# A change to a kernel

A Trainium2 kernel in raw Bass for eight cores. Each change is traced through the code before it is run; then its result is given, and at the end why.

## The inputs

From the reference program:

~~~python
D_MODEL = 1024
BATCH = 1
SEQ = 512
DEPTH = 2
Q_BLOCK = 128
SB_HEADS = 8
SB_HEAD_DIM = 64
MLA_HEADS = 8
MLA_NOPE_DIM = 64
MLA_ROPE_DIM = 32
MLA_V_DIM = 64
MLA_Q_RANK = 768
MLA_KV_RANK = 256
ROPE_THETA = 10000.0
CONV_WIDTH = D_MODEL
CONV_K = 3
D_FF = 2816
LN_EPS = 1e-5
RMS_EPS = 1e-6
DEEPNORM_ALPHA = (2 * DEPTH) ** 0.25
DEEPNORM_BETA = (8 * DEPTH) ** -0.25
N_EVEN = (DEPTH + 1) // 2
N_ODD = DEPTH // 2
SB_WIDTH = SB_HEADS * SB_HEAD_DIM
MLA_WIDTH = MLA_HEADS * MLA_V_DIM
MIX_IN_SPLITS = (SB_WIDTH, 2 * SB_WIDTH, 3 * SB_WIDTH,
                 3 * SB_WIDTH + MLA_Q_RANK, 3 * SB_WIDTH + MLA_Q_RANK + MLA_KV_RANK)
MIX_IN_WIDTH = 3 * SB_WIDTH + MLA_Q_RANK + MLA_KV_RANK + MLA_ROPE_DIM
kernel_name = "hybrid_stickbreak_mla_shortconv_macaron"
_drawn_inputs = setup_inputs
def setup_inputs(seed: int = 0) -> dict:
    key = jax.random.key(seed)
    ks = jax.random.split(key, 16)
    n = lambda k, shape: jax.random.normal(k, shape, jnp.float32)
    mix_out_in = SB_WIDTH + MLA_WIDTH
    return {
        "x": n(ks[0], (BATCH, SEQ, D_MODEL)),
        "ln_g": 1.0 + 0.02 * n(ks[1], (DEPTH, 3, D_MODEL)),
        "ln_b": 0.02 * n(ks[2], (DEPTH, 3, D_MODEL)),
        "ffn_w_gate": _dense(ks[3], (DEPTH, 2, D_MODEL, D_FF), D_MODEL),
        "ffn_w_up": _dense(ks[4], (DEPTH, 2, D_MODEL, D_FF), D_MODEL),
        "ffn_w_down": _dense(ks[5], (DEPTH, 2, D_FF, D_MODEL), D_FF, DEEPNORM_BETA),
        "mix_w_in": _dense(ks[6], (N_EVEN, D_MODEL, MIX_IN_WIDTH), D_MODEL),
        "mla_q_norm_g": 1.0 + 0.02 * n(ks[7], (N_EVEN, MLA_Q_RANK)),
        "mla_w_uq": _dense(ks[8], (N_EVEN, MLA_Q_RANK, MLA_HEADS * (MLA_NOPE_DIM + MLA_ROPE_DIM)), MLA_Q_RANK),
        "mla_kv_norm_g": 1.0 + 0.02 * n(ks[9], (N_EVEN, MLA_KV_RANK)),
        "mla_w_ukv": _dense(ks[10], (N_EVEN, MLA_KV_RANK, MLA_HEADS * (MLA_NOPE_DIM + MLA_V_DIM)), MLA_KV_RANK),
        "mix_w_out": _dense(ks[11], (N_EVEN, mix_out_in, D_MODEL), mix_out_in, DEEPNORM_BETA),
        "conv_w_in": _dense(ks[12], (N_ODD, D_MODEL, 3 * CONV_WIDTH), D_MODEL),
        "conv_w": _dense(ks[13], (N_ODD, CONV_K, CONV_WIDTH), CONV_K),
        "conv_w_out": _dense(ks[14], (N_ODD, CONV_WIDTH, D_MODEL), CONV_WIDTH, DEEPNORM_BETA),
    }
def setup_inputs(seed=0):
    import zlib
    import numpy as np
    out = dict(_drawn_inputs(seed))
    spreads = {}
    factors = {'mla_q_norm_g': 8.0, 'mla_kv_norm_g': 8.0}
    for name, (base, spread) in spreads.items():
        noise = np.random.default_rng([zlib.crc32(name.encode()), seed]).standard_normal(out[name].shape)
        drawn = base * np.exp(spread * noise) if base else spread * noise
        out[name] = __import__('jax').numpy.asarray(drawn.astype(out[name].dtype))
    for name, factor in factors.items():
        out[name] = (out[name] * factor).astype(out[name].dtype)
    return out
~~~

## The kernel

This version passes the check below. Parts that the changes do not touch are left out, as marked.

~~~python
from contextlib import ExitStack
import numpy as np
import concourse.bass as bass
from concourse import mybir
F32 = mybir.dt.float32
F32R = mybir.dt.float32r
ALU = mybir.AluOpType
ACT = mybir.ActivationFunctionType
AX = mybir.AxisListType
CORES = 8
P = 128
S = 512
D = 1024
F = 2816
KT = D // P
TT = S // P
FT = F // P
HALF = D // 2
OWN = S // CORES
HALO = 2
R = OWN + HALO
UNIT = 2048
SLOTS = 3
CHUNK = 256
CHUNKS = F // CHUNK
ALPHA = 4.0 ** 0.25
LN_EPS = 1e-5
RMS_EPS = 1e-6
SB_W = 512
HEADS = 8
# ... lines 31 to 40 left out
GROUP = HEADS // 2
# ... lines 42 to 52 left out
U_UKV = U_VSB + 2
# ... lines 54 to 56 left out
U_CONV = U_FFN3 + 3 * CHUNKS
U_COUT = U_CONV + 12
U_FFN4 = U_COUT + 4
UNITS = U_FFN4 + 3 * CHUNKS
WIDTH = [UNIT] * UNITS
for _u in list(range(U_CQ, U_QSB)) + list(range(U_UQ, U_KSB)):
    WIDTH[_u] = 2 * Q_RANK
for _u in range(U_CKV, U_UQ):
    WIDTH[_u] = 4 * CKV
# ... lines 66 to 93 stand in the diff
C_TRI, C_ONES, C_OWN_ROWS, C_REST_COLS, C_TRI_OWN = (C_MIXER + P * n for n in range(5))
C_KEEP = C_MIXER + 5 * P
C_PEN = C_KEEP + TT * R
# ... lines 97 to 100 left out
def ffn_units(base):
    a, b, d = [], [], []
    for i in range(CHUNKS):
        a.append(base + (2 * i if i < 2 else 3 * i - 1))
        b.append(a[i] + 1)
        d.append(base + (3 * i + 4 if i < CHUNKS - 1 else 3 * CHUNKS - 1))
    return a, b, d
POOL_UNITS = {0: [U_CQ + 3, U_QSB + 1], 1: [U_OUT + 2, U_OUT + 3, U_FFN2]}
POOL_LO = [u for units in POOL_UNITS.values() for u in units]
def build_trunk(nc, x, stream, ln_g, ln_b, q_norm_g, kv_norm_g, taps_in, consts, out):
    with ExitStack() as ctx:
        at = [16512]
        def place(name, shape, dt, offset=None):
            size = int(np.prod(shape[1:])) * 4
            if offset is None:
                offset = at[0]
                at[0] += size + -size % 32
# ... lines 118 to 123 stand in the diff
        cst_at = at[0]
        cst = place("cst", [P, C_COLS], F32)
        qg = place("qg", [P, Q_RANK], F32)
# ... lines 127 to 143 left out
        xn = place("xn", [P, TT, D], F32)
        h = place("h", [P, FT, S], F32)
        left_at = at[0]
        left_hi = [place(f"left_hi{s}", [P, 2, S], F32R) for s in range(2)]
        left_lo = [place(f"left_lo{s}", [P, 2, S], F32R) for s in range(2)]
        tail_at = at[0]
        gs = place("gs", [P, 2, S], F32)
        more_left_at = left_at + 8448
        tail_at = more_left_at + 4 * UNIT
        KB = 1024
# ... lines 154 to 173 left out
        more_at = [z0 + 8 * KB * n for n in range(4)] + [spare_at, spare_at + 8 * KB, more_left_at, cst_at + 4 * C_MIXER]
        xo_hi = place("xo_hi", [P, KT, R], F32R, left_at)
        xo_lo = place("xo_lo", [P, KT, R], F32R, left_at + 2112)
        mixT_hi = place("mixT_hi", [P, KT, R], F32R, left_at)
        mixT_lo = place("mixT_lo", [P, KT, R], F32R, left_at + 2112)
        hT_hi = [place(f"hT_hi{n}", [P, 2, R], F32R, left_at + 4224 + 544 * n) for n in range(2)]
        hT_lo = [place(f"hT_lo{n}", [P, 2, R], F32R, left_at + 5312 + 544 * n) for n in range(2)]
        cqT_hi = place("cqT_hi", [P, QK, R], F32R, left_at + 10624)
        cqT_lo = place("cqT_lo", [P, QK, R], F32R, left_at + 12224)
        h_nat = [place(f"h_nat{n}", [P, CHUNK], F32, tail_at + KB * n) for n in range(2)]
        g_nat = place("g_nat", [P, CHUNK], F32, tail_at + 2 * KB)
        u_nat = place("u_nat", [P, SB_W], F32, tail_at)
        c_nat = place("c_nat", [P, SB_W], F32, tail_at + 2 * KB)
# ... lines 187 to 202 stand in the diff
        keep = cst[:, C_KEEP:C_KEEP + TT * R].rearrange("p (t q) -> p t q", t=TT)
        penalty = cst[:, C_PEN:C_PEN + TT * R].rearrange("p (t q) -> p t q", t=TT)
        causal = cst[0:R, C_CAUSAL:C_CAUSAL + S]
# ... lines 206 to 214 left out
        raw_full = [sem(f"raw_full{s}") for s in range(RAW_SLOTS)]
        gb_full = sem("gb_full")
        out_stored = sem("out_stored")
        w_hi_done = sem("w_hi_done")
        w_lo_done = sem("w_lo_done")
        pool_lo_done = sem("pool_lo_done")
        unit_done = sem("unit_done")
        y_done = sem("y_done")
        turned = sem("turned")
        xT_hi_done = sem("xT_hi_done")
        xT_ready = sem("xT_ready")
# ... lines 226 to 280 left out
        mix_hi_done = sem("mix_hi_done")
        mix_ready = sem("mix_ready")
        g_done = sem("g_done")
        ho_done = sem("ho_done")
        ho_turned = sem("ho_turned")
        hT_hi_done = sem("hT_hi_done")
        hT_ready = sem("hT_ready")
        c_copied = sem("c_copied")
# ... lines 289 to 298 stand in the diff
                return y_done, 2 * TT + 2 * n
            return unit_done, u + 1 - sum(last < u for last in STAGE_LAST)
        def lo_done(u):
            if u in POOL_LO:
# ... lines 303 to 309 stand in the diff
        SPARE_BANK = 0
        KSB_BANKS = (2, 3, 7, 6)
        MLA_S_BANKS, MLA_T_BANKS, PV_BANKS = (0, 1), (3, 6), (4, 5)
        CONV_TURN_BANKS = ((3, 6), (7, 0))
        ROWS = {1: R, 2: R, 3: R, 4: OWN, 5: OWN}
# ... lines 315 to 321 stand in the diff
                    more[4]: (q_turned, 1), more[5]: (mla_pv_done, GROUP), more[6]: done(U_UQ + 2),
                    more[7]: (max_ready, HEADS)}
            def load_unit(u):
# ... lines 325 to 335 stand in the diff
                sp.dma_start(xn[:, t, :], x[t * P:(t + 1) * P, :]).then_inc(x_in[t], 16)
            sp.dma_start(ident, consts[:, C_IDENT:C_IDENT + P]).then_inc(ident_in, 16)
            for t in range(TT):
                load_x(t)
            for cut, part in zip(FIRST_CUTS, first_in):
                sp.dma_start(raw[0][:, cut], stream[0, :, cut]).then_inc(part, 16)
            load_unit(1)
            load_unit(2)
            sp.dma_start(cst[:, P:C_COLS], consts[:, P:C_COLS]).then_inc(consts_in, 16)
            sp.dma_start(taps[:], taps_in).then_inc(consts_in, 16)
            for u in range(SLOTS, UNITS):
                load_unit(u)
            for half in range(2):
                cut = slice(half * HALF, (half + 1) * HALF)
                sp.wait_ge(x_done, TT + 2 * 4 + half + 1)
                sp.dma_start(out[:, cut], xn[0:OWN, 0, cut]).then_inc(out_stored, 16)
            sp.wait_ge(out_stored, 32)
        @block.tensor
        def _(pe):
            def product3(dst, left, right, first, last, **more):
                pe.matmul(dst, left[0], right[0], start=first, stop=False, **more)
# ... lines 357 to 366 stand in the diff
                for kt in range(KT):
                    mm = pe.transpose(ps[:, 2 * t + kt // 4, (kt % 4) * P:(kt % 4 + 1) * P],
                                      xn[:, t, kt * P:(kt + 1) * P], ident)
# ... lines 370 to 388 left out
            for i in range(CHUNKS):
                for n, (read, last) in enumerate(((silu_done, silu_done), (h_done, h_done))):
# ... lines 391 to 395 left out
                    hi, lo = words(u, KT)
# ... lines 397 to 406 left out
            def project_down(u, t, half, f, first, last):
                j = u - U_DOWN
                hi, lo = (w[:, f, half * HALF:(half + 1) * HALF] for w in words(u, 2))
# ... lines 410 to 448 left out
            def rank_units(u0, n_units, left, between=None):
                kts = 2 * n_units
                for u in range(u0, u0 + n_units):
                    wait_unit(u)
                    hi, lo = words(u, 2)
# ... lines 454 to 461 left out
            def wide_units(u0, bank, left, halves_ready=None):
                for u in (u0, u0 + 1):
# ... lines 464 to 466 left out
                    hi, lo = words(u, 4)
# ... lines 468 to 534 left out
            def cumulate(g):
                pe.wait_ge(stick_ready, g + 1)
                for i in range(TT):
                    if i == 0:
                        parts = [(0, C_TRI_OWN)] + [(j, C_REST_COLS) for j in range(1, TT)]
                    else:
                        parts = [(0, C_OWN_ROWS), (i, C_TRI)] + [(j, C_ONES) for j in range(i + 1, TT)]
# ... lines 542 to 553 left out
            def values(u, tiles):
                hi, lo = words(u, 4)
# ... lines 556 to 578 left out
            hi, lo = words(U_UKV, 4)
# ... lines 580 to 617 left out
            def out_unit(u0, y, left, u, last):
                wait_unit(u)
                hi, lo = words(u, 2)
                for half in range(2):
                    cut = slice(half * HALF, (half + 1) * HALF)
                    for k in range(2):
                        kt = 2 * (u - u0) + k
                        mm = own_product(y[half], HALF, left(kt), (hi[:, k, cut], lo[:, k, cut]), kt == 0,
                                         last and k == 1)
                    if last:
                        mm.then_inc(y_done, 1)
                if not last:
                    mm.then_inc(unit_done, 1)
# ... lines 631 to 636 left out
            pe.wait_ge(mix_ready, 2)
# ... lines 638 to 640 left out
            pe.wait_ge(mix_ready, 4)
# ... lines 642 to 649 left out
            pe.wait_ge(mix_ready, 6)
            out_unit(U_OUT, Y_BANKS[1], mix_left, U_OUT + 2, False)
            pe.wait_ge(mix_ready, 8)
# ... lines 653 to 660 stand in the diff
                for _ in range(n):
                    pe.matmul(ps[:, SPARE_BANK, 0:P], ident, ident, start=True, stop=True)
# ... lines 663 to 678 stand in the diff
                    pe.wait_ge(ho_done, CHUNKS * nth + i + 1)
                    for f in range(2):
                        mm = pe.transpose(ps[:, 2 + i % 2, f * rows_n:(f + 1) * rows_n],
                                          h_nat[i % 2][0:rows_n, f * P:(f + 1) * P], ident[0:rows_n, 0:rows_n])
                    mm.then_inc(ho_turned, 1)
                def down(i):
                    u, last = d[i], i == CHUNKS - 1
                    wait_unit(u)
                    pe.wait_ge(hT_ready, CHUNKS * nth + i + 1)
                    hi, lo = words(u, 2)
                    for half in range(2):
                        cut = slice(half * HALF, (half + 1) * HALF)
                        for f in range(2):
                            mm = own_product(Y_BANKS[k][half], HALF, h_left(i, f), (hi[:, f, cut], lo[:, f, cut]),
                                             i == 0 and f == 0, last and f == 1)
                        if last:
                            mm.then_inc(y_done, 1)
                    if not last:
                        mm.then_inc(unit_done, 1)
                for i in range(CHUNKS + 1):
                    if i < CHUNKS:
                        if i >= 2:
                            pe.wait_ge(ho_done, CHUNKS * nth + i - 1)
# ... lines 702 to 706 left out
                    if i < CHUNKS:
                        if i == 0:
                            own_ready(k, 1)
# ... lines 710 to 720 stand in the diff
                    mm = pe.matmul(ps[:, bank, m * R:(m + 1) * R], src[0:R, m * P:(m + 1) * P], halo_first,
                                   start=True, stop=True)
                mm.then_inc(ub_turned, 1)
            for j in range(2):
                for n, read in enumerate((c_copied, u_done, b_copied)):
                    if j == 1:
                        pe.wait_ge(read, 1)
                    wide_units(U_CONV + 6 * j + 2 * n, n, xo_left,
                               (lambda half: own_ready(4, half)) if j == n == 0 else None)
                    if j == 1 and n == 0:
# ... lines 731 to 744 stand in the diff
            def step(inst):
# ... lines 746 to 760 stand in the diff
                    act.activation(xT_hi[:, 4 * half:4 * half + 4, t * P:(t + 1) * P],
# ... lines 762 to 778 stand in the diff
                    act.wait_ge(*done(U_DOWN + j - 2))
                act.activation(left_hi[j % 2][:], h[:, 2 * j:2 * j + 2, :], ACT.Copy).then_inc(left_hi_done, 1)
            for t in range(TT):
                turn_hi(t, t)
            for cut, part, signal in zip(FIRST_CUTS, first_in, (first_hi_done, w_hi_done)):
                act.wait_ge(part, 16)
                act.activation(w_hi[0][:, cut], raw[0][:, cut], ACT.Copy).then_inc(signal, 1)
            split_hi(1)
            split_hi(2)
            for i in range(CHUNKS):
                for c in range(2):
                    act.wait_ge(*((half_done, 2 * i + 1) if c == 0 else done(2 * i)))
                    if i >= 1:
                        act.wait_ge(h_done, 2 * (i - 1) + c + 1)
                    act.activation(gs[:, c, :], ps[:, 4 * (i % 2) + c, :], ACT.Silu).then_inc(silu_done, 1)
# ... lines 794 to 888 left out
            def mla_turned_copy(n):
# ... lines 890 to 892 left out
                act.activation(pT[n // PAIR % 2][:, :, n % PAIR, :],
                               ps[:, MLA_T_BANKS[n % 2], 0:TT * R].rearrange("p (t q) -> p t q", t=TT),
                               ACT.Copy).then_inc(pT_copied, 1)
# ... lines 896 to 906 left out
            act.wait_ge(mla_pv_done, GROUP)
# ... lines 908 to 910 left out
            def own_ffn(k, base, nth):
                a, b, d = ffn_units(base)
# ... lines 913 to 971 stand in the diff
                split_hi(u + 1 + SLOTS)
                act.wait_ge(*done(u + 1))
                if j == 1:
                    act.wait_ge(u_done, 1)
                act.activation(c_nat[0:R, :], ps[0:R, 0, :], ACT.Copy).then_inc(c_copied, 1)
                split_hi(u + 2 + SLOTS)
# ... lines 978 to 998 stand in the diff
            def step(inst):
                inst.then_inc(dve_step, 1)
                steps[0] += 1
# ... lines 1002 to 1012 stand in the diff
                    dve.wait_ge(xT_hi_done, 2 * m + half + 1)
                    k4 = slice(4 * half, 4 * half + 4)
                    dve.tensor_tensor(xT_lo[:, k4, t * P:(t + 1) * P],
# ... lines 1016 to 1028 stand in the diff
                return [slice(half * HALF, (half + 1) * HALF) for half in range(2)]
            def norm_stats(n, rows_n, t, banks, scale, stage):
# ... lines 1031 to 1043 stand in the diff
                step(dve.bn_aggr(mean_var[rows_, :], stats[rows_, :, :].rearrange("p a b -> p (a b)")))
                settle()
                dve.tensor_scalar(veps[rows_, :], mean_var[rows_, 1:2], LN_EPS / scale ** 2, None,
                                  ALU.add).then_inc(var_ready, 1)
            def norm_apply(n, rows_n, t, stage):
                rows_ = slice(0, rows_n)
                dve.wait_ge(gb_full, 32 * (stage + 1))
                for cut in halves() if stage else [slice(0, D)]:
# ... lines 1052 to 1055 left out
                    dve.scalar_tensor_tensor(xn[rows_, t, cut], xn[rows_, t, cut], rstd[rows_, :], gb[rows_, 1, cut],
                                             ALU.mult, ALU.add).then_inc(x_done, 1)
            def close_own(k, scale):
                norm_stats(TT + k - 1, ROWS[k], 0, Y_BANKS[k], scale, k)
                norm_apply(TT + k - 1, ROWS[k], 0, k)
            def left_low(j):
                dve.wait_ge(left_hi_done, j + 1)
                dve.tensor_tensor(left_lo[j % 2][:], h[:, 2 * j:2 * j + 2, :], left_hi[j % 2][:],
                                  ALU.subtract).then_inc(left_ready, 1)
# ... lines 1065 to 1103 left out
            def root_mean(col, n_cols, width, scale):
                rows_ = slice(0, R if col == 0 else P)
# ... lines 1106 to 1222 left out
            def mla_norm(n):
# ... lines 1224 to 1227 left out
                dve.tensor_scalar(p, p, p_sum[0:R, n:n + 1], None, ALU.mult).then_inc(p_ready, 1)
# ... lines 1229 to 1238 left out
            mix_pairs_low(GROUP, 1)
            close_own(1, 1.0)
            def own_ffn(k, base, nth):
# ... lines 1242 to 1295 stand in the diff
            turn_own_lo(2, U_FFN3 + 1)
            split_lo(U_FFN3 + 2)
            own_ffn(3, U_FFN3, 1)
            turn_own_lo(3, U_CONV + 1)
            split_lo(U_CONV + 2)
            def conv_half(j):
# ... lines 1302 to 1305 left out
                if j == 1:
                    dve.wait_ge(mix_ready, 8 + 1)
# ... lines 1308 to 1312 left out
                for n in range(1, 3):
                    tap(n, conv_tap)
                    step(dve.tensor_tensor(conv_acc[:], conv_acc[:], conv_tap[:], ALU.add))
# ... lines 1316 to 1327 stand in the diff
                split_lo(u + 1 + SLOTS)
                split_lo(u + 2 + SLOTS)
                dve.wait_ge(c_copied, j + 1)
                dve.wait_ge(*done(u + 3))
                if j == 1:
                    dve.wait_ge(ub_turned, 1)
                dve.tensor_tensor(u_nat[0:R, :], c_nat[0:R, :], ps[0:R, 1, :], ALU.mult).then_inc(u_done, 1)
# ... lines 1335 to 1352 stand in the diff
            pool.dma_start(qg[0:R, :], q_norm_g.partition_broadcast(R)).then_inc(gains_in, 16)
            pool.dma_start(kvg[:], kv_norm_g.partition_broadcast(P)).then_inc(gains_in, 16)
            pool.wait_ge(pool_ready, 1)
            def load_gb(stage, rows_n):
                pool.dma_start(gb[0:rows_n, 0, :], ln_g[stage].partition_broadcast(rows_n)).then_inc(gb_full, 16)
                pool.dma_start(gb[0:rows_n, 1, :], ln_b[stage].partition_broadcast(rows_n)).then_inc(gb_full, 16)
# ... lines 1359 to 1362 left out
                pool.tensor_tensor(rstd[0:rows_n, :], veps[0:rows_n, :], half_neg[0:rows_n, :],
                                   ALU.pow).then_inc(rstd_ready, 1)
            load_gb(0, P)
# ... lines 1366 to 1372 stand in the diff
                    subtract(U_CQ + 3)
                root(t, P)
            subtract(U_QSB + 1)
            for n, (rows_n, cols) in enumerate(((R, slice(0, 1)), (P, slice(1, 1 + TT)))):
                pool.wait_ge(mean_ready, n + 1)
                for c in range(cols.start, cols.stop):
                    inst = pool.tensor_tensor(rms[0:rows_n, c:c + 1], mean_sq[0:rows_n, c:c + 1], half_neg[0:rows_n, :],
# ... lines 1380 to 1384 left out
            for k in range(1, 6):
                if k == 1:
                    pool.wait_ge(*done(U_UKV))
# ... lines 1388 to 1394 left out
    place = core * OWN + np.concatenate([np.arange(OWN), np.arange(-HALO, 0), np.arange(OWN, S - HALO)])
# ... lines 1396 to 1418 left out
def weight_stream(w):
# ... lines 1420 to 1426 left out
    gate, up, down = w["ffn_w_gate"], w["ffn_w_up"], w["ffn_w_down"]
    for i in range(CHUNKS):
        cut = slice(i * CHUNK, (i + 1) * CHUNK)
# ... lines 1430 to 1432 left out
    for base, layer, n in ((U_FFN2, 0, 1), (U_FFN3, 1, 0), (U_FFN4, 1, 1)):
# ... lines 1434 to 1453 left out
    for j in range(2):
        for n, part in enumerate((1, 2, 0)):
            at = part * D + j * SB_W
# ... lines 1457 to 1459 left out
def kernel(**inputs):
# ... lines 1461 to 1473 left out
    for core in range(CORES):
# ... lines 1475 to 1479 left out
    args = [nc.dram_tensor(n, maps[0][n].shape, F32, kind="ExternalInput").ap() for n in order]
    args.append(nc.dram_tensor("trunk_out", (OWN, D), F32, kind="ExternalOutput").ap())
# ... lines 1482 to 1484 left out
~~~

## The check

Each version is built for the chip and then run in the instruction-level simulator with its race detector on. The run must end, and the outputs must be finite and agree with the reference within bounds. A version can fail by a data race, a semaphore race, a deadlock, NaN or inf, wrong values, a read of memory that it has not written, or a refusal by the build. The simulator fills memory that was never written with NaN and refuses most reads of bytes that still belong to an earlier tile. The race detector takes semaphore waits and drains, with what follows from them, as order. Queue order serves between TensorE's matmuls and transposes, except in the row-tile case below; on another engine it does not order a compute instruction's write after an earlier compute instruction's read, whatever the distance. It also counts as data races, when nothing orders them, two engines on one PSUM bank and 32-partition quadrant, reads included; two matmuls from different row tiles of one tiling mode into one bank and quadrant; and two Pool instructions in which different Q7 cores both read or both write the same 16 partitions, the cores being counted from each operand's start partition. A wait on an engine's compute instruction covers its earlier compute instructions. Most reads of SBUF or PSUM bytes last written under another tensor's name are refused, padding included.

## Change 1, to the kernel above

~~~diff
--- before.py
+++ after.py
@@ -66,28 +66,32 @@
 STAGE_LAST = (U_CQ - 1, U_FFN2 - 1, U_FFN3 - 1, U_CONV - 1, U_FFN4 - 1, UNITS - 1)
 BLOCKS = 5
 MORE = 8
-MORE_W = 2
 BLOCK0, MORE0 = SLOTS, SLOTS + BLOCKS
-RAW_SLOTS = SLOTS + BLOCKS + MORE
+FREED0 = SLOTS + BLOCKS + MORE
+RAW_SLOTS = FREED0 + 2 * SLOTS
 U_BLOCKS = U_CQ + SLOTS
+def split_last(w):
+    return max(u for u in range(U_COUT) if u % SLOTS == w)
 def raw_slots():
-    block, more = range(BLOCK0, MORE0), range(MORE0, RAW_SLOTS)
+    block, more = range(BLOCK0, MORE0), range(MORE0, FREED0)
     slot = [u % SLOTS for u in range(U_BLOCKS)]
     slot += list(block)
     slot += [0, 1, 2, block[1], block[4], more[6], 0, 1, 2, block[4], more[6], 0, more[4], 1, 2, more[2], more[3],
              block[0], more[0], more[1], block[1], block[2], more[6], block[3], 0, more[4], more[7], more[5], block[4]]
     def by_age(slots):
         return sorted(slots, key=lambda s: max(u for u in range(len(slot)) if slot[u] == s))
-    ring, start = by_age(range(RAW_SLOTS)), len(slot)
-    while len(slot) < U_FFN4:
+    ring, start = by_age(range(FREED0)), len(slot)
+    while len(slot) < U_COUT:
         slot.append(ring[(len(slot) - start) % len(ring)])
-    ring = by_age(s for s in range(RAW_SLOTS) if not MORE0 <= s < MORE0 + 2 * MORE_W)
+    free = {s: max(u for u in range(len(slot)) if slot[u] == s) - 1.5 for s in range(FREED0)}
+    free.update({FREED0 + n: split_last(n // 2) + 0.5 for n in range(2 * SLOTS)})
     while len(slot) < UNITS:
-        slot.append(ring[(len(slot) - U_FFN4) % len(ring)])
+        s = min(free, key=lambda n: (free[n], n))
+        free[s] = len(slot) + 0.5
+        slot.append(s)
     return slot, [slot[1:u + 1].count(slot[u]) for u in range(UNITS)]
 RAW_SLOT, RAW_FILL = raw_slots()
-W_SLOT = [u % SLOTS if u < U_FFN4 else (u - U_FFN4) % (SLOTS + MORE_W) for u in range(UNITS)]
-W_BEFORE = [max((v for v in range(u) if W_SLOT[v] == W_SLOT[u]), default=None) for u in range(UNITS)]
+W_BEFORE = [u - SLOTS if u >= SLOTS else None for u in range(U_COUT)]
 C_IDENT = 0
 C_HALO_FIRST = P
 C_MIXER = C_HALO_FIRST + R + -(P + R) % 8
@@ -118,6 +122,7 @@
             return nc.alloc_sbuf_tensor_at(name, shape, dt, offset=offset)
         def sem(name):
             return ctx.enter_context(nc.semaphore(name))
+        w_at = at[0]
         w_hi = [place(f"w_hi{s}", [P, UNIT], F32R) for s in range(SLOTS)]
         w_lo = [place(f"w_lo{s}", [P, UNIT], F32R) for s in range(SLOTS)]
         raw = [place(f"raw{s}", [P, UNIT], F32) for s in range(SLOTS)]
@@ -187,16 +192,13 @@
         conv_tap = place("conv_tap", [P, GROUP, OWN], F32, tail_at + 2 * KB)
         b_nat = place("b_nat", [P, SB_W], F32, tail_at + 4 * KB)
         conv_acc = place("conv_acc", [P, GROUP, OWN], F32, tail_at + 6 * KB)
-        xo_pair = place("xo_pair", [P, KT, 2 * OWN], F32R, left_at)
-        mix_pair = place("mix_pair", [P, KT, 2 * OWN], F32R, left_at + 4224)
-        hT_pair = [place(f"hT_pair{n}", [P, 2, 2 * OWN], F32R, left_at + 4224 + KB * n) for n in range(2)]
-        low_nat = place("low_nat", [P, 2 * CHUNK], F32, tail_at + 3 * KB)
-        gu_nat = place("gu_nat", [P, 2 * CHUNK], F32, tail_at + 5 * KB)
-        y_low = place("y_low", [P, D], F32, tail_at)
+        xo_own = place("xo_own", [P, KT, OWN], F32, left_at)
+        mix_own = place("mix_own", [P, KT, OWN], F32, left_at + 4224)
+        hT_own = [place(f"hT_own{n}", [P, 2, OWN], F32, left_at + 4224 + 512 * n) for n in range(2)]
+        y_high = place("y_high", [P, HALF], F32, tail_at)
         raw += [place(f"raw_block{n}", [P, UNIT], F32, block_at + 8 * KB * n) for n in range(BLOCKS)]
         raw += [place(f"raw_more{n}", [P, UNIT], F32, more_at[n]) for n in range(MORE)]
-        w_hi += [place(f"w_hi{SLOTS + n}", [P, UNIT], F32R, more_at[2 * n]) for n in range(MORE_W)]
-        w_lo += [place(f"w_lo{SLOTS + n}", [P, UNIT], F32R, more_at[2 * n + 1]) for n in range(MORE_W)]
+        raw += [place(f"raw_freed{n}", [P, UNIT], F32, w_at + 8 * KB * (n % 2 * SLOTS + n // 2)) for n in range(2 * SLOTS)]
         ps = ctx.enter_context(nc.psum_tensor("ps", [P, 8, 512], F32))
         ps_flat = ps[:].rearrange("p b n -> p (b n)")
         ident = cst[:, C_IDENT:C_IDENT + P]
@@ -289,10 +291,7 @@
         b_copied = sem("b_copied")
         u_done = sem("u_done")
         ub_turned = sem("ub_turned")
-        low_copied = sem("low_copied")
-        gu_done = sem("gu_done")
-        y_low_copied = sem("y_low_copied")
-        conv_done = sem("conv_done")
+        y_high_copied = sem("y_high_copied")
         def done(u):
             if u in STAGE_LAST:
                 n = STAGE_LAST.index(u)
@@ -303,7 +302,7 @@
                 return pool_lo_done, POOL_LO.index(u) + 1
             return w_lo_done, u + 1 - sum(v < u for v in POOL_LO)
         def words(u, parts):
-            return [w[W_SLOT[u]][:, 0:WIDTH[u]].rearrange("p (k n) -> p k n", k=parts) for w in (w_hi, w_lo)]
+            return [w[u % SLOTS][:, 0:WIDTH[u]].rearrange("p (k n) -> p k n", k=parts) for w in (w_hi, w_lo)]
         OWN_FFNS = (U_FFN2, U_FFN3, U_FFN4)
         Y_BANKS = {1: (2, 7), 2: (4, 5), 3: (4, 5), 4: (4, 5), 5: (4, 5)}
         TURN_BANK = 6
@@ -315,7 +314,7 @@
         block = ctx.enter_context(nc.Block())
         @block.sync
         def _(sp):
-            block, more = range(BLOCK0, MORE0), range(MORE0, RAW_SLOTS)
+            block, more = range(BLOCK0, MORE0), range(MORE0, FREED0)
             room = {block[0]: (z_done, 2), block[1]: (sb_pv_done, 2), block[2]: (s_done, GROUP),
                     block[3]: (s_done, HEADS), block[4]: (mla_pv_done, GROUP), more[0]: (sb_pv_done, 2),
                     more[1]: (sb_pv_done, 2), more[2]: done(U_VSB + 1), more[3]: done(U_VSB + 1),
@@ -325,11 +324,13 @@
                 s = RAW_SLOT[u]
                 before = [v for v in range(u) if RAW_SLOT[v] == s]
                 if before:
-                    sp.wait_ge(*lo_done(before[-1]))
+                    sp.wait_ge(*(lo_done(before[-1]) if before[-1] < U_COUT else done(before[-1])))
+                elif s >= FREED0:
+                    sp.wait_ge(*done(split_last((s - FREED0) // 2)))
                 first = U_UQ + 3 if s == more[6] else U_OUT + 2
                 if u >= first and s in room and RAW_SLOT.index(s, first) == u:
                     sp.wait_ge(*room[s])
-                elif s >= BLOCK0 and not before:
+                elif BLOCK0 <= s < FREED0 and not before:
                     sp.wait_ge(left_ready, 2 * (s - BLOCK0) + 3)
                 sp.dma_start(raw[s][:, 0:WIDTH[u]], stream[u, :, 0:WIDTH[u]]).then_inc(raw_full[s], 16)
             def load_x(t):
@@ -357,10 +358,14 @@
                 pe.matmul(dst, left[0], right[1], start=False, stop=False, **more)
                 return pe.matmul(dst, left[1], right[0], start=False, stop=last, **more)
             def own_product(bank, n, left, right, first, last):
-                if len(left) == 2:
-                    return product3(ps[0:R, bank, 0:n], left, right, first, last)
-                pe.matmul(ps[:, bank, 0:n], left[0], right[0], start=first, stop=False)
-                return pe.matmul(ps[:, bank, 0:n], left[0], right[1], start=False, stop=last)
+                return product3(ps[0:R, bank, 0:n], left, right, first, last)
+            def own_half(half, bank, n, left, right, first, last):
+                rows_h = slice(half * OWN, (half + 1) * OWN)
+                return pe.matmul(ps[rows_h, bank, 0:n], left, right, start=first, stop=last,
+                                 tile_position=(0, half * OWN), skip_group_check=True)
+            def wait_raw(u, parts):
+                pe.wait_ge(raw_full[RAW_SLOT[u]], 16 * RAW_FILL[u])
+                return raw[RAW_SLOT[u]][:].rearrange("p (k n) -> p k n", k=parts)
             def wait_unit(u):
                 pe.wait_ge(*lo_done(u))
             def turn_tile(m, t):
@@ -653,8 +658,6 @@
             out_unit(U_OUT, Y_BANKS[1], mix_left, U_OUT + 3, True)
             def xo_left(kt):
                 return xo_hi[:, kt, :], xo_lo[:, kt, :]
-            def pair_left(kt):
-                return (mix_pair[:, kt, :],)
             def own_ready(k, half):
                 pe.wait_ge(xT_ready, 4 * TT + 2 * (k - 2) + half + 1)
             def keep_clock(n):
@@ -663,16 +666,14 @@
             def own_ffn(k, base, nth):
                 a, b, d = ffn_units(base)
                 rows_n = ROWS[k]
-                def x_left(kt):
-                    return xo_left(kt) if k < 5 else (xo_pair[:, kt, :],)
                 def h_left(i, f):
-                    return (hT_hi[i % 2][:, f, :], hT_lo[i % 2][:, f, :]) if k < 5 else (hT_pair[i % 2][:, f, :],)
+                    return hT_hi[i % 2][:, f, :], hT_lo[i % 2][:, f, :]
                 def gate_up(u, i, k0):
                     wait_unit(u)
                     hi, lo = words(u, 4)
                     for q in range(4):
                         kt = k0 + q
-                        mm = own_product(i % 2, 2 * CHUNK, x_left(kt), (hi[:, q, :], lo[:, q, :]), kt == 0,
+                        mm = own_product(i % 2, 2 * CHUNK, xo_left(kt), (hi[:, q, :], lo[:, q, :]), kt == 0,
                                          kt == KT - 1)
                     mm.then_inc(unit_done, 1)
                 def turn_hidden(i):
@@ -710,11 +711,65 @@
                         gate_up(b[i], i, 4)
                     if i >= 1:
                         down(i - 1)
+            def last_ffn():
+                a, b, d = ffn_units(U_FFN4)
+                def gate_up(u, i, k0):
+                    w = wait_raw(u, 4)
+                    for q in range(4):
+                        kt = k0 + q
+                        for n in range(2):
+                            mm = own_half(n, i % 2, CHUNK, xo_own[:, kt, :], w[:, q, n * CHUNK:(n + 1) * CHUNK],
+                                          kt == 0, kt == KT - 1)
+                    mm.then_inc(unit_done, 1)
+                def turn_hidden(i):
+                    pe.wait_ge(ho_done, 2 * CHUNKS + i + 1)
+                    for f in range(2):
+                        mm = pe.transpose(ps[:, 2 + i % 2, f * OWN:(f + 1) * OWN],
+                                          h_nat[i % 2][0:OWN, f * P:(f + 1) * P], ident[0:OWN, 0:OWN])
+                    mm.then_inc(ho_turned, 1)
+                def down(i):
+                    last = i == CHUNKS - 1
+                    w = wait_raw(d[i], 2)
+                    pe.wait_ge(hT_ready, 2 * CHUNKS + i + 1)
+                    for f in range(2):
+                        for half in range(2):
+                            mm = own_half(half, Y_BANKS[5][half], HALF, hT_own[i % 2][:, f, :],
+                                          w[:, f, half * HALF:(half + 1) * HALF], i == 0 and f == 0, last and f == 1)
+                            if last and f == 1:
+                                mm.then_inc(y_done, 1)
+                    if not last:
+                        mm.then_inc(unit_done, 1)
+                for i in range(CHUNKS + 1):
+                    if i < CHUNKS:
+                        if i >= 2:
+                            pe.wait_ge(ho_done, 2 * CHUNKS + i - 1)
+                        if i == 0:
+                            own_ready(5, 0)
+                        gate_up(a[i], i, 0)
+                    if i >= 1:
+                        turn_hidden(i - 1)
+                    if i < CHUNKS:
+                        if i == 0:
+                            own_ready(5, 1)
+                        gate_up(b[i], i, 4)
+                    if i >= 1:
+                        down(i - 1)
             turn_own(1)
             own_ffn(2, U_FFN2, 0)
             turn_own(2)
             own_ffn(3, U_FFN3, 1)
             turn_own(3)
+            def conv_out(u):
+                w, last = wait_raw(u, 2), u == U_FFN4 - 1
+                for k in range(2):
+                    kt = 2 * (u - U_COUT) + k
+                    for half in range(2):
+                        mm = own_half(half, Y_BANKS[4][half], HALF, mix_own[:, kt, :],
+                                      w[:, k, half * HALF:(half + 1) * HALF], kt == 0, kt == KT - 1)
+                        if kt == KT - 1:
+                            mm.then_inc(y_done, 1)
+                if not last:
+                    mm.then_inc(unit_done, 1)
             def turn_conv(src, ready, bank, j):
                 pe.wait_ge(ready, j + 1)
                 for m in range(GROUP):
@@ -731,14 +786,14 @@
                         turn_conv(b_nat, b_copied, CONV_TURN_BANKS[0][1], 0)
                 turn_conv(u_nat, u_done, CONV_TURN_BANKS[j][0], j)
             pe.wait_ge(mix_ready, 8 + 1)
-            out_unit(U_COUT, Y_BANKS[4], pair_left, U_COUT, False)
+            conv_out(U_COUT)
             turn_conv(b_nat, b_copied, CONV_TURN_BANKS[1][1], 1)
-            out_unit(U_COUT, Y_BANKS[4], pair_left, U_COUT + 1, False)
+            conv_out(U_COUT + 1)
             pe.wait_ge(mix_ready, 8 + 2)
-            out_unit(U_COUT, Y_BANKS[4], pair_left, U_COUT + 2, False)
-            out_unit(U_COUT, Y_BANKS[4], pair_left, U_COUT + 3, True)
+            conv_out(U_COUT + 2)
+            conv_out(U_COUT + 3)
             turn_own(4)
-            own_ffn(5, U_FFN4, 2)
+            last_ffn()
         @block.scalar
         def _(act):
             steps = [0]
@@ -746,15 +801,13 @@
                 inst.then_inc(act_step, 1)
                 steps[0] += 1
             def split_hi(u):
-                if u >= UNITS:
+                if u >= U_COUT:
                     return
                 s = RAW_SLOT[u]
                 act.wait_ge(raw_full[s], 16 * RAW_FILL[u])
                 if W_BEFORE[u] is not None:
                     act.wait_ge(*done(W_BEFORE[u]))
-                elif u >= SLOTS:
-                    act.wait_ge(*lo_done(U_FFN4 - 1))
-                act.activation(w_hi[W_SLOT[u]][:, 0:WIDTH[u]], raw[s][:, 0:WIDTH[u]], ACT.Copy).then_inc(w_hi_done, 1)
+                act.activation(w_hi[u % SLOTS][:, 0:WIDTH[u]], raw[s][:, 0:WIDTH[u]], ACT.Copy).then_inc(w_hi_done, 1)
             def turn_hi(m, t):
                 for half in range(2):
                     act.wait_ge(turned, 2 * m + half + 1)
@@ -762,17 +815,15 @@
                                    ps[:, 2 * t + half, :].rearrange("p (k n) -> p k n", k=4),
                                    ACT.Copy).then_inc(xT_hi_done, 1)
             def turn_own_hi(k):
-                dst = xo_hi[:] if k < 4 else xo_pair[:, :, 0:OWN]
+                dst, signal = (xo_hi, xT_hi_done) if k < 4 else (xo_own, xT_ready)
                 for half in range(2):
                     act.wait_ge(turned, 4 * TT + 2 * (k - 1) + half + 1)
                     act.activation(dst[:, 4 * half:4 * half + 4, :],
                                    ps[:, TURN_BANK + half, 0:4 * ROWS[k]].rearrange("p (k n) -> p k n", k=4),
-                                   ACT.Copy).then_inc(xT_hi_done, 1)
-            def copy_low(k):
-                for half in range(2):
-                    act.wait_ge(y_done, 2 * TT + 2 * (k - 1) + half + 1)
-                    act.activation(y_low[0:OWN, half * HALF:(half + 1) * HALF], ps[OWN:P, Y_BANKS[k][half], :],
-                                   ACT.Copy).then_inc(y_low_copied, 1)
+                                   ACT.Copy).then_inc(signal, 1)
+            def copy_high(k):
+                act.wait_ge(y_done, 2 * TT + 2 * (k - 1) + 2)
+                act.activation(y_high[0:OWN, :], ps[OWN:P, Y_BANKS[k][1], :], ACT.Copy).then_inc(y_high_copied, 1)
             def left_high(j):
                 act.wait_ge(h_done, 2 * j + 2)
                 if j >= 2:
@@ -913,59 +964,27 @@
                 rows_n = ROWS[k]
                 def hidden_hi(i):
                     act.wait_ge(ho_turned, CHUNKS * nth + i + 1)
-                    act.activation(hT_hi[i % 2][:] if k < 5 else hT_pair[i % 2][:, :, 0:OWN],
-                                   ps[:, 2 + i % 2, 0:2 * rows_n].rearrange("p (f q) -> p f q", f=2),
+                    act.activation(hT_hi[i % 2][:], ps[:, 2 + i % 2, 0:2 * rows_n].rearrange("p (f q) -> p f q", f=2),
                                    ACT.Copy).then_inc(hT_hi_done, 1)
                 def silu(i):
-                    gate = ps[0:rows_n, i % 2, 0:CHUNK]
-                    if k == 5:
-                        act.wait_ge(gu_done, i + 1)
-                        gate = gu_nat[0:OWN, 0:CHUNK]
-                    act.activation(g_nat[0:rows_n, :], gate, ACT.Silu).then_inc(g_done, 1)
-                def gate_copies(i):
                     act.wait_ge(*done(b[i]))
-                    if k == 5:
-                        act.activation(low_nat[0:OWN, :], ps[OWN:P, i % 2, :], ACT.Copy).then_inc(low_copied, 1)
-                    else:
-                        silu(i)
-                ahead = SLOTS if k < 5 else SLOTS + MORE_W
-                for u in range(base + SLOTS + 1, base + ahead):
-                    split_hi(u)
+                    act.activation(g_nat[0:rows_n, :], ps[0:rows_n, i % 2, 0:CHUNK], ACT.Silu).then_inc(g_done, 1)
                 for i in range(CHUNKS):
                     if i >= 1:
                         hidden_hi(i - 1)
-                    if k < 5:
-                        split_hi(a[i] + ahead)
-                        gate_copies(i)
-                        split_hi(b[i] + ahead)
-                    elif i == 0:
-                        split_hi(a[0] + ahead)
-                        gate_copies(i)
-                        silu(i)
-                    else:
-                        split_hi(a[i] + ahead if i > 1 else b[0] + ahead)
-                        gate_copies(i)
-                        if i == CHUNKS - 2:
-                            silu(i)
-                        split_hi(b[i] + ahead if i > 1 else a[1] + ahead)
-                        if i != CHUNKS - 2:
-                            silu(i)
-                        if i == 1:
-                            split_hi(b[1] + ahead)
+                    split_hi(a[i] + SLOTS)
+                    silu(i)
+                    split_hi(b[i] + SLOTS)
                     if 1 <= i < CHUNKS - 1:
-                        split_hi(d[i - 1] + ahead)
+                        split_hi(d[i - 1] + SLOTS)
                 hidden_hi(CHUNKS - 1)
-                split_hi(d[CHUNKS - 2] + ahead)
-                split_hi(d[CHUNKS - 1] + ahead)
+                split_hi(d[CHUNKS - 2] + SLOTS)
+                split_hi(d[CHUNKS - 1] + SLOTS)
             turn_own_hi(1)
             own_ffn(2, U_FFN2, 0)
             turn_own_hi(2)
             own_ffn(3, U_FFN3, 1)
             turn_own_hi(3)
-            def conv_mix_hi(j):
-                act.wait_ge(conv_done, j + 1)
-                act.activation(mix_pair[:, GROUP * j:GROUP * (j + 1), 0:OWN], conv_acc[:],
-                               ACT.Copy).then_inc(mix_hi_done, 1)
             for j in range(2):
                 u = U_CONV + 6 * j
                 split_hi(u + SLOTS)
@@ -978,21 +997,17 @@
                 split_hi(u + 3 + SLOTS)
                 split_hi(u + 4 + SLOTS)
                 if j == 1:
-                    conv_mix_hi(0)
                     act.wait_ge(ub_turned, 2)
                 act.wait_ge(*done(u + 5))
                 act.activation(b_nat[0:R, :], ps[0:R, 2, :], ACT.Copy).then_inc(b_copied, 1)
                 split_hi(u + 5 + SLOTS)
-            split_hi(U_COUT + SLOTS)
-            conv_mix_hi(1)
-            split_hi(U_COUT + 1 + SLOTS)
-            copy_low(4)
-            split_hi(U_COUT + 2 + SLOTS)
-            split_hi(U_COUT + 3 + SLOTS)
-            split_hi(U_FFN4 + SLOTS)
+            copy_high(4)
             turn_own_hi(4)
-            own_ffn(5, U_FFN4, 2)
-            copy_low(5)
+            for i in range(CHUNKS):
+                b = ffn_units(U_FFN4)[1]
+                act.wait_ge(*done(b[i]))
+                act.activation(g_nat[OWN:P, :], ps[0:OWN, i % 2, 0:CHUNK], ACT.Silu).then_inc(g_done, 1)
+            copy_high(5)
         @block.vector
         def _(dve):
             steps = [0]
@@ -1002,11 +1017,11 @@
             def settle():
                 dve.wait_ge(dve_step, steps[0])
             def split_lo(u):
-                if u >= UNITS or u in POOL_LO:
+                if u >= U_COUT or u in POOL_LO:
                     return
                 dve.wait_ge(w_hi_done, u + 1)
                 cut = slice(0, WIDTH[u])
-                dve.tensor_tensor(w_lo[W_SLOT[u]][:, cut], raw[RAW_SLOT[u]][:, cut], w_hi[W_SLOT[u]][:, cut],
+                dve.tensor_tensor(w_lo[u % SLOTS][:, cut], raw[RAW_SLOT[u]][:, cut], w_hi[u % SLOTS][:, cut],
                                   ALU.subtract).then_inc(w_lo_done, 1)
             def turn_lo(m, t):
                 for half in range(2):
@@ -1016,13 +1031,12 @@
                                       ps[:, 2 * t + half, :].rearrange("p (k n) -> p k n", k=4),
                                       xT_hi[:, k4, t * P:(t + 1) * P], ALU.subtract).then_inc(xT_ready, 1)
             def turn_own_lo(k, u):
-                hi, lo = (xo_hi[:], xo_lo[:]) if k < 4 else (xo_pair[:, :, 0:OWN], xo_pair[:, :, OWN:2 * OWN])
                 for half in range(2):
                     dve.wait_ge(xT_hi_done, 4 * TT + 2 * (k - 1) + half + 1)
                     k4 = slice(4 * half, 4 * half + 4)
-                    dve.tensor_tensor(lo[:, k4, :],
+                    dve.tensor_tensor(xo_lo[:, k4, :],
                                       ps[:, TURN_BANK + half, 0:4 * ROWS[k]].rearrange("p (k n) -> p k n", k=4),
-                                      hi[:, k4, :], ALU.subtract).then_inc(xT_ready, 1)
+                                      xo_hi[:, k4, :], ALU.subtract).then_inc(xT_ready, 1)
                     if half == 0:
                         split_lo(u)
             def halves():
@@ -1031,13 +1045,14 @@
                 rows_ = slice(0, rows_n)
                 y0 = 2 * t if stage == 0 else 2 * TT + 2 * (stage - 1)
                 for half, cut in enumerate(halves()):
-                    dve.wait_ge(y_done, y0 + half + 1)
-                    step(dve.scalar_tensor_tensor(xn[rows_, t, cut], xn[rows_, t, cut], ALPHA / scale,
-                                                  ps[rows_, banks[half], :], ALU.mult, ALU.add))
-                    if stage >= 4:
-                        dve.wait_ge(y_low_copied, 2 * (stage - 4) + half + 1)
-                        settle()
-                        step(dve.tensor_tensor(xn[rows_, t, cut], xn[rows_, t, cut], y_low[rows_, cut], ALU.add))
+                    y = ps[rows_, banks[half], :]
+                    if stage >= 4 and half == 1:
+                        dve.wait_ge(y_high_copied, stage - 3)
+                        y = y_high[rows_, :]
+                    else:
+                        dve.wait_ge(y_done, y0 + half + 1)
+                    step(dve.scalar_tensor_tensor(xn[rows_, t, cut], xn[rows_, t, cut], ALPHA / scale, y,
+                                                  ALU.mult, ALU.add))
                     settle()
                     step(dve.bn_stats(stats[rows_, half, :], xn[rows_, t, cut]))
                 settle()
@@ -1242,54 +1257,36 @@
                 a, b, d = ffn_units(base)
                 rows_n = ROWS[k]
                 def hidden_lo(i):
-                    hi, lo = hT_hi[i % 2][:], hT_lo[i % 2][:]
-                    if k == 5:
-                        hi, lo = hT_pair[i % 2][:, :, 0:OWN], hT_pair[i % 2][:, :, OWN:2 * OWN]
                     dve.wait_ge(hT_hi_done, CHUNKS * nth + i + 1)
-                    dve.tensor_tensor(lo, ps[:, 2 + i % 2, 0:2 * rows_n].rearrange("p (f q) -> p f q", f=2), hi,
-                                      ALU.subtract).then_inc(hT_ready, 1)
-                def add_halves(i):
-                    dve.wait_ge(low_copied, i + 1)
-                    dve.tensor_tensor(gu_nat[0:OWN, :], ps[0:OWN, i % 2, :], low_nat[0:OWN, :],
-                                      ALU.add).then_inc(gu_done, 1)
-                def gate(i):
-                    up = ps[0:rows_n, i % 2, CHUNK:2 * CHUNK]
-                    if k == 5:
-                        dve.wait_ge(gu_done, i + 1)
-                        up = gu_nat[0:OWN, CHUNK:2 * CHUNK]
-                    dve.wait_ge(g_done, CHUNKS * nth + i + 1)
-                    dve.tensor_tensor(h_nat[i % 2][0:rows_n, :], g_nat[0:rows_n, :], up, ALU.mult).then_inc(ho_done, 1)
-                ahead = SLOTS if k < 5 else SLOTS + MORE_W
-                for u in range(base + SLOTS, base + ahead):
-                    split_lo(u)
+                    dve.tensor_tensor(hT_lo[i % 2][:], ps[:, 2 + i % 2, 0:2 * rows_n].rearrange("p (f q) -> p f q", f=2),
+                                      hT_hi[i % 2][:], ALU.subtract).then_inc(hT_ready, 1)
                 for i in range(CHUNKS):
                     if i >= 1:
                         hidden_lo(i - 1)
-                    if k < 5:
-                        split_lo(a[i] + ahead)
-                    if k == 5:
-                        if i >= 2:
-                            split_lo(a[i] + ahead - 1)
-                        add_halves(i)
-                        if i == 1:
-                            split_lo(b[0] + ahead)
-                        gate(i)
-                        if i == 0:
-                            split_lo(a[0] + ahead)
-                        else:
-                            split_lo(a[i] + ahead)
-                            split_lo(b[i] + ahead)
-                    elif i < CHUNKS - 1:
-                        gate(i)
-                        split_lo(b[i] + ahead)
-                    else:
-                        gate(i)
-                    if k < 5 and 1 <= i < CHUNKS - 1:
-                        split_lo(d[i - 1] + ahead)
+                    split_lo(a[i] + SLOTS)
+                    dve.wait_ge(g_done, CHUNKS * nth + i + 1)
+                    dve.tensor_tensor(h_nat[i % 2][0:rows_n, :], g_nat[0:rows_n, :],
+                                      ps[0:rows_n, i % 2, CHUNK:2 * CHUNK], ALU.mult).then_inc(ho_done, 1)
+                    if i < CHUNKS - 1:
+                        split_lo(b[i] + SLOTS)
+                    if 1 <= i < CHUNKS - 1:
+                        split_lo(d[i - 1] + SLOTS)
                 hidden_lo(CHUNKS - 1)
-                if k < 5:
-                    split_lo(b[CHUNKS - 1] + ahead)
+                split_lo(b[CHUNKS - 1] + SLOTS)
                 close_own(k, 0.5)
+            def last_ffn():
+                def turned_copy(i):
+                    dve.wait_ge(ho_turned, 2 * CHUNKS + i + 1)
+                    dve.tensor_copy(hT_own[i % 2][:], ps[:, 2 + i % 2, 0:2 * OWN].rearrange("p (f q) -> p f q",
+                                                                                          f=2)).then_inc(hT_ready, 1)
+                for i in range(CHUNKS):
+                    if i >= 1:
+                        turned_copy(i - 1)
+                    dve.wait_ge(g_done, 2 * CHUNKS + i + 1)
+                    dve.tensor_tensor(h_nat[i % 2][0:OWN, :], g_nat[OWN:P, :], ps[OWN:P, i % 2, 0:CHUNK],
+                                      ALU.mult).then_inc(ho_done, 1)
+                turned_copy(CHUNKS - 1)
+                close_own(5, 0.5)
             turn_own_lo(1, U_FFN2 + 1)
             split_lo(U_FFN2 + 2)
             own_ffn(2, U_FFN2, 0)
@@ -1316,12 +1313,8 @@
                     settle()
                 gate = ps[:, b_bank, 0:GW].rearrange("p (m q) -> p m q", m=GROUP)[:, :, HALO:R]
                 dve.wait_ge(ub_turned, 2 * j + 2)
-                dve.tensor_tensor(conv_acc[:], conv_acc[:], gate, ALU.mult).then_inc(conv_done, 1)
-            def conv_lo(j):
-                cut = slice(GROUP * j, GROUP * (j + 1))
-                dve.wait_ge(mix_hi_done, 8 + j + 1)
-                dve.tensor_tensor(mix_pair[:, cut, OWN:2 * OWN], conv_acc[:], mix_pair[:, cut, 0:OWN],
-                                  ALU.subtract).then_inc(mix_ready, 1)
+                dve.tensor_tensor(mix_own[:, GROUP * j:GROUP * (j + 1), :], conv_acc[:], gate,
+                                  ALU.mult).then_inc(mix_ready, 1)
             for j in range(2):
                 u = U_CONV + 6 * j
                 split_lo(u + SLOTS)
@@ -1335,18 +1328,11 @@
                 if j == 1:
                     conv_half(0)
                 split_lo(u + 3 + SLOTS)
-                if j == 1:
-                    conv_lo(0)
                 split_lo(u + 4 + SLOTS)
                 split_lo(u + 5 + SLOTS)
             conv_half(1)
-            conv_lo(1)
-            split_lo(U_COUT + SLOTS)
-            split_lo(U_COUT + 1 + SLOTS)
             close_own(4, 1.0)
-            turn_own_lo(4, U_FFN4 + 1)
-            split_lo(U_FFN4 + 2)
-            own_ffn(5, U_FFN4, 2)
+            last_ffn()
         @block.gpsimd
         def _(pool):
             pool.memset(half_neg[:], -0.5).then_inc(pool_ready, 1)
@@ -1366,7 +1352,7 @@
             def subtract(u):
                 pool.wait_ge(w_hi_done, u + 1)
                 cut = slice(0, WIDTH[u])
-                pool.tensor_tensor(w_lo[W_SLOT[u]][:, cut], raw[RAW_SLOT[u]][:, cut], w_hi[W_SLOT[u]][:, cut],
+                pool.tensor_tensor(w_lo[u % SLOTS][:, cut], raw[RAW_SLOT[u]][:, cut], w_hi[u % SLOTS][:, cut],
                                    ALU.subtract).then_inc(pool_lo_done, 1)
             for t in range(TT):
                 if t == TT - 1:
~~~

### Trace

1. The hunks, in order.
   - Slot tables: `RAW_SLOTS = FREED0 + 2 * SLOTS`, six new raw slots; units from `U_COUT` on are no longer split.
   - `w_at` marks the weight area. `xo_own`, `mix_own`, `hT_own`, `y_high` replace the pair buffers; `raw_freed` lies on `w_hi`/`w_lo`.
   - Semaphores: four removed, `y_high_copied` added.
   - SP: new waits in `load_unit`.
   - PE: `own_half`, `wait_raw`, `last_ffn`, `conv_out`; column tiles on rows 0:64 and 64:128.
   - ACT: `copy_high`, `turn_own_hi(4)` signalling `xT_ready`, a silu into `g_nat[OWN:P]`.
   - DVE: `norm_stats` takes `y_high`; `mix_own` is written directly; new `last_ffn`.
   - Pool: index rename only.

2. Raw placement. `w_hi` has three tiles of 2048*4 = 8192 bytes, then `w_lo` three, contiguous from `w_at`. `raw_freed{n}` sits at `w_at + 8 KB * (n%2*3 + n//2)`: n=0 is `w_hi0`, n=1 `w_lo0`, n=2 `w_hi1`, n=5 `w_lo2`. Exact tile overlap, with no growth of space. Semaphores grow by 6-4+1 = 3.

3. Can a DMA into a freed slot meet a reader of the old split? The wait is `done(split_last((s - FREED0) // 2))`, the last unit below `U_COUT` with that remainder, so PE has finished reading both words. The Pool or DVE subtract that read `w_hi` came before PE's `lo_done` wait. `split_hi` and `split_lo` return at `u >= U_COUT`, so no later writer exists. Closed.

4. Old raw slots. With `before[-1] < U_COUT` the wait is `lo_done`, which covers DVE's read and, through `w_hi_done`, ACT's. With `before[-1] >= U_COUT` it is `done`, PE's direct read. First pick: slots last used sixteen units back have age near U_COUT-17.5, below the freed ones at U_COUT-2.5 to U_COUT-0.5, so `U_COUT` goes to an old slot. Every SP wait that the change adds names a lower unit and PE takes units in number order, so these waits cannot block PE for ever.
   `RAW_FILL` counts every fill except unit 0. A refill follows the reader's wait, so two fills of one slot never share a count.

5. Are all units below `U_COUT` split exactly once? FFN3 on ACT ends at d[9]+3 = base+34 and d[10]+3 = base+35, which are U_CONV+1 and U_CONV+2. DVE ends at b[10]+3 = base+33, then the explicit U_CONV+1 and U_CONV+2. Conv j=1 reaches u+2+SLOTS = U_CONV+11 = U_COUT-1; u+3+SLOTS returns. Counts hold. `W_BEFORE[u] = u - SLOTS` is the old value for these units.

6. PE column tiles. `own_half` gives M=64, K=128, output rows 0:64 or 64:128, position (0, 0) or (0, 64). Both operands are F32 tensors. The second half's `start=True` follows the first's in the same bank: does it clear the first group's bits? The Trainium skill's PSUM page confines the clear to the quadrants written, so quadrants 0-1 and 2-3 are independent. Both tiles share row position 0, so no row-tile conflict. Outputs have 256 or 512 fp32 columns, within a bank.

7. `conv_out`. `mix_own` occupies left_at+4224 to +6272, over FFN3's `hT_hi`/`hT_lo`. DVE writes it after `close_own(3)`, which waited for PE's last FFN3 `y_done`. `mix_ready` goes 9 after `conv_half(0)`, 10 after `conv_half(1)`; PE waits 9 before kt 0-3 and 10 before kt 4-7. The multiply that signals 9 is also the last reader of `conv_acc`, and `conv_half(1)` waits `mix_ready` 9, so the removed `conv_done` is covered.
   Deadlock? `conv_half(1)` needs `ub_turned` 4: PE gives 1 (u0), 2 (b0), 3 (u1), then 4 after `conv_out(U_COUT)`, which needs only 9. It proceeds.

8. Stage 4 result. Half 0 is bank 4 rows 0:64, read by DVE at y_done y0+1. Half 1 is bank 5 rows 64:128, copied by ACT into `y_high[0:64]` at y0+2, with DVE waiting `y_high_copied` 1 (2 at stage 5). The banks differ, so PE on bank 5 and DVE on bank 4 do not collide. `y_high` covers `u_nat`/`h_nat` bytes; the last PE read of `u_nat` precedes `y_done`. DVE reads `y_high` in a `step` followed by `settle()`, so its later `h_nat` write over those bytes is ordered by a semaphore.

9. `turn_own_hi(4)`. `xT_ready` stands at 16+6 = 22 from DVE; ACT gives 23 and 24, and `own_ready(5, 0/1)` waits for exactly those. ACT's increments follow `turned`, which follows PE's waits for 22, so no mixed meeting. `xo_own` overlays `xo_hi`; PE's conv reads and DVE's earlier `xo_hi` read precede through `xT_ready` and `turned`.

10. `last_ffn`, trip 0: PE a0, b0 into bank 0; ACT waits done(b0), writes `g_nat[64:128]` from rows 0:64; DVE waits `g_done` 23, multiplies with `ps[64:128]` into `h_nat0[0:64]`. The multiply's inputs both start at partition 64 and only one is in SBUF. A shift of output partitions by a quadrant multiple breaks no rule printed.
    Trip 1: a1 into bank 1, `turn_hidden(0)` after `ho_done` 23, b1, `down(0)`. ACT's `g_nat` write for chunk 1 waits done(b1), which PE issues after waiting for chunk 0's multiply, so the single `g_nat` is safe.
    Middle trip 5: a5 into bank 1 waits `ho_done` 22+4, meaning chunk 3 finished. `turned_copy(4)` writes `hT_own0`; its `ho_turned` came after `down(2)` in PE order. `h_nat1` was transposed for chunk 3 before DVE's rewrite, by the `ho_turned` 27 wait.
    Last: `turn_hidden(10)`, `down(10)` raises `y_done` twice. Unit order 0,1,2,3,4(d0),5,6,7(d1) agrees with `done`.

11. Correction to the banks for step 10: bank 0 was last read by `conv_half(1)` as its gate, and `keep_clock` may write bank 0. PE had already waited `mix_ready` 10, after that read. Bank 2's last conv copy precedes `b_copied` 2. Banks 4 and 5 are free after the bank reads in `close_own(4)` and `copy_high(4)`, both ahead of `xT_ready` 23.

12. `g_nat` lies over `c_nat` and `conv_tap`, whose DVE reads precede `mix_ready` 10. `hT_own` lies over `mix_own`, read by PE before stage 4's `y_done`. Each new buffer is written under its own name over the rows later read.

13. Values: unit layouts k=4 (gate 0:256, up 256:512) and k=2 are the earlier ones; full F32 products replace the split sums, so accuracy should not fall. Weighing: no fault found. The riskiest new access is the DMA into `raw_freed` over the split weights, closed by `done(split_last(...))`. What remains is how the builder takes `tile_position` with fp32. A pass is forecast.

Verdict before the run: it passes the check (chance of passing: 83 in 100).

### Result

The version passed the check. It also gave the right result on a Trainium2 chip.

## Why change 1 passed

A near version failed with a data race:

~~~text
RaceCondition: Single-core race (core 0)
WRITE(raw_freed0_144) without proper synchronization with prior op READ(w_hi0_49) which is PE instruction #3341, but this WRITE is only synchronized with PE instructions through #3338. The current op is SDMA packets on HWDGE queue of SP (qSPDynamicHW) engines 0,1,2,3,4,5,6,7,8,9,10,11,12,13,14,15 (#155 on engine 0).
Prior Instruction I-4179 :  PE Matmult out=[dt.float32@ps_set+1024:[[4096, 66], [1, 512]]] in=[dt.float32r@w_hi0_49_set:[[2048, 128], [1, 512]], dt.float32r@xo_lo_109_set:[[528, 128], [1, 66]]] start_tensor_calc=False stop_tensor_calc=False tile_size=(128, 128) tile_position=(0, 0) 
[cut]
~~~

From that version to this one:

~~~diff
--- before.py
+++ after.py
@@ -71,4 +71,6 @@
 RAW_SLOTS = FREED0 + 2 * SLOTS
 U_BLOCKS = U_CQ + SLOTS
+def split_last(w):
+    return max(u for u in range(U_COUT) if u % SLOTS == w)
 def raw_slots():
     block, more = range(BLOCK0, MORE0), range(MORE0, FREED0)
@@ -83,5 +85,5 @@
         slot.append(ring[(len(slot) - start) % len(ring)])
     free = {s: max(u for u in range(len(slot)) if slot[u] == s) - 1.5 for s in range(FREED0)}
-    free.update({FREED0 + n: U_COUT - SLOTS + n // 2 + 0.5 for n in range(2 * SLOTS)})
+    free.update({FREED0 + n: split_last(n // 2) + 0.5 for n in range(2 * SLOTS)})
     while len(slot) < UNITS:
         s = min(free, key=lambda n: (free[n], n))
@@ -325,5 +327,5 @@
                     sp.wait_ge(*(lo_done(before[-1]) if before[-1] < U_COUT else done(before[-1])))
                 elif s >= FREED0:
-                    sp.wait_ge(*done(U_COUT - SLOTS + (s - FREED0) // 2))
+                    sp.wait_ge(*done(split_last((s - FREED0) // 2)))
                 first = U_UQ + 3 if s == more[6] else U_OUT + 2
                 if u >= first and s in room and RAW_SLOT.index(s, first) == u:
~~~

The easiest place to break is the DMA into a `raw_freed` slot, since those bytes are the split weights that PE may still be reading. What keeps it right is `sp.wait_ge(*done(split_last((s - FREED0) // 2)))`, where `split_last` finds the last unit below `U_COUT` whose `u % SLOTS` equals that buffer's index.

The near version waited for `done(U_COUT - SLOTS + (s - FREED0) // 2)`, which assumes that buffer 0 belongs to unit `U_COUT - 3`. The message shows otherwise. The write to `raw_freed0` was ordered only through PE #3338, while #3341 still read `w_hi0` against `xo_lo` into offset 1024, which is bank 2. That fits the third product of kt 0 in unit `U_COUT - 2`, the first of the last two bank-2 units, with #3338 likely the end of `U_COUT - 3`. So buffer 0 is last used by `U_COUT - 2`, buffer 1 by `U_COUT - 1` and buffer 2 by `U_COUT - 3`.

The same correction in `free.update` gives each freed slot its true age. The rule comes from the check and the message: a DMA that overwrites bytes must be ordered after their last reader. The column-tiled starts also hold, because the PSUM page limits the clear to the written quadrants.

The trace in hindsight. Step 3 decided it: it tied each freed slot to the last unit of the same remainder, which is the very point that the near version missed. It did not work out that the remainders are rotated, but `split_last` needs no such count. The counts 22, 23 and 24 on `xT_ready`, 9 and 10 on `mix_ready`, and 26 and 27 in the middle trip all recount.

Step 11 rests on left-out lines for where `keep_clock` is called, and step 3 on the left-out increments inside `wide_units`. Step 13 left open how the builder takes `tile_position` with fp32; the pass settles that, and the separate chip run settles the chip's result.

To carry over. When a retired ring buffer is reused under a new name, derive the unit that last read each buffer from the ring's own modulus, not from its distance to the end, and make the overwriting DMA wait for that unit.
